# A change to a kernel

A Trainium2 kernel in Tile. Each change is traced through the code before it is run; then its result is given, and at the end why.

## The inputs

From the reference program:

~~~python
D_MODEL = 1024
BATCH = 1
SEQ = 1024
DEPTH = 1
MIX_WIDTH = D_MODEL
SB_WIDTH = MIX_WIDTH // 2
SB_HEAD_DIM = 64
SB_HEADS = SB_WIDTH // SB_HEAD_DIM
HG_WIDTH = MIX_WIDTH - SB_WIDTH
HG_HEAD_DIM = 128
HG_HEADS = HG_WIDTH // HG_HEAD_DIM
D_FF = 2816
Q_BLOCK = 128
HG_CHUNK = 64
EPS = 1e-6
IN_WIDTHS = (SB_WIDTH, SB_WIDTH, SB_WIDTH, HG_WIDTH, HG_WIDTH, HG_WIDTH, HG_WIDTH)
IN_COLS = sum(IN_WIDTHS)
IN_SPLITS = tuple(int(s) for s in np.cumsum(IN_WIDTHS)[:-1])
kernel_name = "hybrid_stickbreak_hgrn2_macaron"
_drawn_inputs = setup_inputs
def setup_inputs(seed: int = 0) -> dict:
    key = jax.random.key(seed)
    ks = jax.random.split(key, 20)
    f32 = jnp.float32
    def normal(k, shape, scale):
        return jax.random.normal(k, shape, f32) * scale
    def gain(k, shape):
        return 1.0 + 0.02 * jax.random.normal(k, shape, f32)
    return {
        "x": jax.random.normal(ks[0], (BATCH, SEQ, D_MODEL), f32),
        "ffn1_norm": gain(ks[1], (DEPTH, D_MODEL)),
        "ffn1_w_gate": normal(ks[2], (DEPTH, D_MODEL, D_FF), D_MODEL ** -0.5),
        "ffn1_w_up": normal(ks[3], (DEPTH, D_MODEL, D_FF), D_MODEL ** -0.5),
        "ffn1_w_down": normal(ks[4], (DEPTH, D_FF, D_MODEL), D_FF ** -0.5),
        "mix_norm": gain(ks[5], (DEPTH, D_MODEL)),
        "w_in": normal(ks[6], (DEPTH, D_MODEL, IN_COLS), D_MODEL ** -0.5),
        "sb_out_norm": gain(ks[7], (DEPTH, SB_WIDTH)),
        "hg_lower_bound_logits": normal(ks[8], (DEPTH + 1, HG_WIDTH), 0.1),
        "hg_out_norm": gain(ks[9], (DEPTH, HG_WIDTH)),
        "w_out": normal(ks[10], (DEPTH, MIX_WIDTH, D_MODEL), MIX_WIDTH ** -0.5),
        "ffn2_norm": gain(ks[11], (DEPTH, D_MODEL)),
        "ffn2_w_gate": normal(ks[12], (DEPTH, D_MODEL, D_FF), D_MODEL ** -0.5),
        "ffn2_w_up": normal(ks[13], (DEPTH, D_MODEL, D_FF), D_MODEL ** -0.5),
        "ffn2_w_down": normal(ks[14], (DEPTH, D_FF, D_MODEL), D_FF ** -0.5),
        "final_norm": gain(ks[15], (D_MODEL,)),
    }
def setup_inputs(seed=0):
    import zlib
    import numpy as np
    out = dict(_drawn_inputs(seed))
    spreads = {}
    factors = {'ffn1_norm': 5.615,
     'mix_norm': 3.328,
     'sb_out_norm': 5.211,
     'hg_lower_bound_logits': 8.0,
     'hg_out_norm': 8.0,
     'ffn2_norm': 8.0,
     'final_norm': 2.863}
    for name, (base, spread) in spreads.items():
        noise = np.random.default_rng([zlib.crc32(name.encode()), seed]).standard_normal(out[name].shape)
        drawn = base * np.exp(spread * noise) if base else spread * noise
        out[name] = __import__('jax').numpy.asarray(drawn.astype(out[name].dtype))
    for name, factor in factors.items():
        out[name] = (out[name] * factor).astype(out[name].dtype)
    return out
~~~

## The kernel

This version passes the check below.

~~~python
from contextlib import ExitStack, nullcontext
import concourse.bass as bass
from concourse import mybir
from concourse.masks import make_identity
from concourse._compat import with_exitstack
F32 = mybir.dt.float32
F32R = mybir.dt.float32r
BF16 = mybir.dt.bfloat16
U8 = mybir.dt.uint8
AF = mybir.ActivationFunctionType
ALU = mybir.AluOpType
P = 128
T = 1024
D = 1024
DFF = 2816
HALF = 512
NKC = D // P
NF = DFF // P
EPS = 1e-6
NEG = -1e30
@with_exitstack
def hybrid_layer(ctx: ExitStack, tc, xT, gains, wg1, wu1, wd1, w_in, lbl, w_out, wg2, wu2, wd2, outT):
    nc = tc.nc
    const = ctx.enter_context(tc.tile_pool(name="const", bufs=1))
    xp = ctx.enter_context(tc.tile_pool(name="xp", bufs=18))
    hp = ctx.enter_context(tc.tile_pool(name="hp", bufs=16))
    nrm = ctx.enter_context(tc.tile_pool(name="nrm", bufs=1))
    dram = ctx.enter_context(tc.tile_pool(name="spill", bufs=1, space=bass.MemoryType.DRAM))
    psn = ctx.enter_context(tc.tile_pool(name="psn", bufs=1, space=bass.MemoryType.PSUM))
    def halves(hf):
        return slice(hf * HALF, (hf + 1) * HALF)
    x = {}
    def load_x(src, hf, c):
        t = xp.tile([P, HALF], F32, tag="x", name=f"x_{c}_{hf}")
        nc.sync.dma_start(t, src)
        x[c, hf] = t
    gn = const.tile([P, 40], F32, name="gn")
    nc.scalar.dma_start(gn, gains)
    lb_in = const.tile([P, 2, 4], F32, name="lb_in")
    nc.scalar.dma_start(lb_in, lbl)
    eps = const.tile([P, 1], F32, name="eps")
    nc.vector.memset(eps, EPS)
    over_d = const.tile([P, 1], F32, name="over_d")
    nc.vector.memset(over_d, 1.0 / D)
    over_hg = const.tile([P, 1], F32, name="over_hg")
    nc.vector.memset(over_hg, 1.0 / 128)
    over_sb = const.tile([P, 2], F32, name="over_sb")
    nc.vector.memset(over_sb, 0.0)
    nc.vector.memset(over_sb[0:64, 0:1], 1.0 / 64)
    nc.vector.memset(over_sb[64:128, 1:2], 1.0 / 64)
    ident = const.tile([P, P], F32, name="ident")
    make_identity(nc, ident)
    ident_b = const.tile([P, P], BF16, name="ident_b")
    negm = const.tile([P, P], BF16, name="negm")
    masks = {m: const.tile([P, 64], U8, name=f"mask{m}") for m in (1, 2, 4, 8, 16)}
    lb = const.tile([P, 4], F32, name="lb")
    omlb = const.tile([P, 4], F32, name="omlb")
    def mixer_constants():
        nc.gpsimd.tensor_copy(ident_b, ident)
        nc.gpsimd.memset(negm, NEG)
        nc.gpsimd.affine_select(out=negm, in_=negm, pattern=[[-1, P]], compare_op=ALU.is_ge, fill=0.0,
                                base=0, channel_multiplier=1)
        with tc.tile_pool(name="mtmp", bufs=1) as mp:
            for m, mask in masks.items():
                t = mp.tile([P, 64], F32, tag="mtmp", name="mtmp")
                pat = [P // (2 * m), m]
                nc.gpsimd.memset(t, 1.0)
                nc.gpsimd.affine_select(out=t, in_=t, pattern=[[-2 * m, pat[0]], [0, m]],
                                        compare_op=ALU.is_ge, fill=0.0, base=-m, channel_multiplier=1)
                nc.gpsimd.affine_select(out=t, in_=t, pattern=[[2 * m, pat[0]], [0, m]],
                                        compare_op=ALU.is_ge, fill=0.0, base=2 * m - 1, channel_multiplier=-1)
                nc.gpsimd.tensor_copy(mask, t)
            lmax = mp.tile([P, 4], F32, name="lmax")
            lexp = mp.tile([P, 2, 4], F32, name="lexp")
            nc.vector.tensor_tensor(lmax, lb_in[:, 0], lb_in[:, 1], op=ALU.max)
            for r in range(2):
                nc.vector.tensor_tensor(lexp[:, r], lb_in[:, r], lmax, op=ALU.subtract)
            nc.scalar.activation(lexp, lexp, AF.Exp)
            nc.vector.tensor_tensor(lmax, lexp[:, 0], lexp[:, 1], op=ALU.add)
            nc.vector.reciprocal(lmax, lmax)
            nc.vector.tensor_tensor(lb, lexp[:, 0], lmax, op=ALU.mult)
            nc.vector.tensor_scalar(omlb, lb, -1.0, 1.0, op0=ALU.mult, op1=ALU.add)
    def split(dH, dL, src, eng=None):
        nc.scalar.copy(dH, src)
        (eng or nc.vector).tensor_tensor(dL, src, dH.bitcast(F32), op=ALU.subtract)
    def mm3(ps, w, a, first, last):
        nc.tensor.matmul(ps, lhsT=w[0], rhs=a[0], start=first, stop=False)
        nc.tensor.matmul(ps, lhsT=w[0], rhs=a[1], start=False, stop=False)
        nc.tensor.matmul(ps, lhsT=w[1], rhs=a[0], start=False, stop=last)
    class Weights:
        def __init__(self, stack, raw, units, width, raws=None):
            self.raw = raws or stack.enter_context(tc.tile_pool(name="raw", bufs=raw))
            self.unit = stack.enter_context(tc.tile_pool(name="unit", bufs=units))
            self.width = width
        def load(self, src):
            r = self.raw.tile([P, self.width], F32, tag="raw", name="raw")
            nc.sync.dma_start(r, src)
            H = self.unit.tile([P, self.width], F32R, tag="uH", name="uH")
            L = self.unit.tile([P, self.width], F32R, tag="uL", name="uL")
            split(H, L, r)
            return H, L
    sq_acc = {}
    def sq_accum(hf, c, eng=None, cols=slice(0, HALF)):
        if c == 0 and cols.start == 0:
            sq_acc[hf] = xp.tile([P, HALF], F32, tag="x", name="acc")
        acc = sq_acc[hf][:, cols]
        if c == 0:
            nc.scalar.activation(acc, x[c, hf][:, cols], AF.Square)
        else:
            s = nrm.tile([P, HALF], F32, tag="sq", name="sq", bufs=2)[:, cols]
            nc.scalar.activation(s, x[c, hf][:, cols], AF.Square)
            (eng or nc.vector).tensor_tensor(acc, acc, s, op=ALU.add)
    last_pe = {}
    def behind(when, k):
        names = [n for at, n in (when or {}).items() if k >= at]
        return tc.issue_after(last_pe[names[-1]]) if names else nullcontext()
    def rms_of(tiles):
        ps = psn.tile([P, HALF], F32, tag="pn", name="pn")
        at = 0
        for sumsq, sel, w in tiles:
            for i in range(sumsq.shape[-1] // P):
                last_pe["rms"] = nc.tensor.matmul(ps[:, at:at + w], lhsT=sumsq[:, i * P:(i + 1) * P], rhs=sel,
                                                  start=True, stop=True).ins
                at += w
        r = nrm.tile([P, 24], F32, tag="rs", name="rs", bufs=2)
        nc.scalar.activation(r[:, :at], ps[:, :at], AF.Sqrt, bias=eps)
        nc.vector.reciprocal(r[:, :at], r[:, :at])
        return r[:, :at]
    def spread(r, w):
        ps = psn.tile([P, HALF], F32, tag="pn", name="pr")
        if w == 2:
            R = nrm.tile([P, 4, 2, 64], F32, tag="sq", name="R", bufs=2)
            nc.vector.tensor_copy(R, r.rearrange("p (i w) -> p i w", w=2).unsqueeze(3).broadcast_to([P, 4, 2, 64]))
            R = R.rearrange("p i w d -> p i (w d)")
        for i in range(r.shape[-1] // w):
            src = r[:, i:i + 1].broadcast_to([P, P]) if w == 1 else R[:, i]
            last_pe["spread"] = nc.tensor.transpose(ps[:, i * P:(i + 1) * P], src, ident).ins
        return ps
    def row_rstd(hf, cols=slice(0, HALF)):
        return spread(rms_of([(sq_acc[hf][:, cols], over_d, 1)]), 1)[:, :cols.stop - cols.start]
    h = {}
    def gain_h(hf, c, g0):
        g = gn[:, g0 + c:g0 + c + 1]
        H = hp.tile([P, HALF], F32R, tag="hH", name="hH")
        L = hp.tile([P, HALF], F32R, tag="hL", name="hL")
        nc.scalar.mul(H, x[c, hf], g)
        nc.vector.scalar_tensor_tensor(L, x[c, hf], g, H.bitcast(F32), op0=ALU.mult, op1=ALU.subtract)
        h[c, hf] = (H, L)
    rstd = {}
    def keep_rstd(hf, pool):
        rstd[hf] = pool.tile([P, HALF], F32, tag="rstd", name="rstd", bufs=2)
        nc.scalar.copy(rstd[hf], row_rstd(hf))
    def norm_h(hf, g0, cols=slice(0, HALF), eng=None):
        r = row_rstd(hf, cols)
        yield
        for c in range(NKC):
            if cols.start == 0:
                h[c, hf] = [hp.tile([P, HALF], F32R, tag=n, name=n) for n in ("hH", "hL")]
            t = xp.tile([P, HALF], F32, tag="x", name="hf")[:, cols]
            nc.vector.scalar_tensor_tensor(t, x[c, hf][:, cols], gn[:, g0 + c:g0 + c + 1], r,
                                           op0=ALU.mult, op1=ALU.mult)
            split(h[c, hf][0][:, cols], h[c, hf][1][:, cols], t, eng(c) if eng else None)
    def sqrt_table():
        t = nrm.tile([P, 1], F32, tag="one", name="one")
        nc.scalar.activation(t, eps, AF.Sqrt)
    def ffn(wg, wu, wd, order, prepare, on_x, on_half, pieces, after=None):
        with ExitStack() as st:
            W = Weights(st, 3, 6, 1024)
            ap = st.enter_context(tc.tile_pool(name="ap", bufs=2))
            ps_gu = st.enter_context(tc.tile_pool(name="ps_gu", bufs=2, space=bass.MemoryType.PSUM))
            ps_dn = st.enter_context(tc.tile_pool(name="ps_dn", bufs=3, space=bass.MemoryType.PSUM))
            def gate_up(G, U, hf, when=None):
                ps = ps_gu.tile([P, 2, HALF], F32, tag="gu", name="gu")
                for k in range(NKC):
                    cs = slice(k * P, (k + 1) * P)
                    with behind(when, k):
                        for i, w in enumerate((G, U)):
                            mm3(ps[:, i], (w[0][:, cs], w[1][:, cs]), h[k, hf], k == 0, k == NKC - 1)
                s = ap.tile([P, HALF], F32, tag="silu", name="silu")
                nc.vector.tensor_tensor(s, ps[:, 0], rstd[hf], op=ALU.mult)
                nc.scalar.activation(s, s, AF.Silu)
                a = ap.tile([P, HALF], F32, tag="act", name="act")
                nc.vector.tensor_tensor(a, ps[:, 1], rstd[hf], op=ALU.mult)
                nc.vector.tensor_tensor(a, s, a, op=ALU.mult)
                H = ap.tile([P, HALF], F32R, tag="aH", name="aH", bufs=5)
                L = ap.tile([P, HALF], F32R, tag="aL", name="aL", bufs=5)
                split(H, L, a)
                return H, L
            def down(Ds, As, hf, on_x, cols=slice(0, HALF)):
                for c in range(NKC):
                    ps = ps_dn.tile([P, HALF], F32, tag="dn", name="dn")[:, cols]
                    cs = slice(c * P, (c + 1) * P)
                    for i, (w, a) in enumerate(zip(Ds, As)):
                        mm3(ps, (w[0][:, cs], w[1][:, cs]), (a[0][:, cols], a[1][:, cols]), i == 0, i == len(Ds) - 1)
                    xt = x[c, hf][:, cols]
                    done = nc.vector.scalar_tensor_tensor(xt, ps, 0.5, xt, op0=ALU.mult, op1=ALU.add)
                    if on_x is not None:
                        with tc.issue_after(done.ins):
                            on_x(hf, c, cols)
            for f0 in range(0, NF, 2):
                last = f0 + 2 >= NF
                A = {}
                GU = []
                for f in (f0, f0 + 1):
                    if f == 0:
                        GU.append(prepare(lambda: (W.load(wg[0]), W.load(wu[0])), ap))
                    else:
                        GU.append((W.load(wg[f]), W.load(wu[f])))
                    if not last:
                        for hf in order:
                            A[f, hf] = gate_up(*GU[-1], hf)
                Ds = [W.load(wd[f]) for f in (f0, f0 + 1)]
                if not last:
                    for hf in order:
                        down(Ds, [A[f, hf] for f in (f0, f0 + 1)], hf, None)
                    if f0 == 0 and after is not None:
                        after()
                    continue
                one, two = order
                As = [gate_up(*gu, one) for gu in GU]
                down(Ds, As, one, on_x)
                As = [gate_up(*GU[0], two)]
                for _ in on_half(one, slice(0, HALF)):
                    pass
                As.append(gate_up(*GU[1], two, {3: "rms", 7: "spread"}))
                sqrt_table()
                for cols in pieces:
                    down(Ds, As, two, on_x, cols)
                    for _ in on_half(two, cols):
                        pass
    def first_h(load, pool):
        load_x(xT[0, :, halves(0)], 0, 0)
        G, U = load()
        for hf in range(2):
            for c in range(NKC):
                if hf + c > 0:
                    load_x(xT[c, :, halves(hf)], hf, c)
                gain_h(hf, c, 0)
                sq_accum(hf, c, nc.gpsimd)
            keep_rstd(hf, pool)
        return G, U
    xs = dram.tile([NKC, P, T], F32, name="xs")
    def spill(hf, c, cols):
        sq_accum(hf, c, None, cols)
        nc.sync.dma_start(xs[c, :, hf * HALF + cols.start:hf * HALF + cols.stop], x[c, hf][:, cols])
    def first_norm(hf, cols):
        return norm_h(0, 8, cols, lambda c: nc.gpsimd) if hf == 0 else ()
    ffn(wg1, wu1, wd1, (0, 1), first_h, spill, first_norm, [slice(0, HALF)], mixer_constants)
    QS, KS, VI, QG, FG, GG = 0, 8, 16, 32, 40, 48
    o = {}
    def head_norms(items):
        tiles = []
        for ot, rec, gcol, gate in items:
            s = nrm.tile([P, HALF], F32, tag="sq", name="sqo", bufs=2)
            nc.scalar.activation(s, ot, AF.Square)
            tiles.append((s, over_hg, 1) if rec else (s, over_sb, 2))
        r = rms_of(tiles)
        at = 0
        for (ot, rec, gcol, gate), (_, _, w) in zip(items, tiles):
            ps = spread(r[:, at:at + 4 * w], w)
            at += 4 * w
            nc.vector.scalar_tensor_tensor(ot, ot, gn[:, gcol:gcol + 1], ps, op0=ALU.mult, op1=ALU.mult)
            if gate is not None:
                nc.vector.tensor_tensor(ot, ot, gate, op=ALU.mult)
    with ExitStack() as mix:
        W = Weights(mix, 3, 5, 512)
        psm = mix.enter_context(tc.tile_pool(name="psm", bufs=2, space=bass.MemoryType.PSUM))
        mx = ExitStack()
        mp = mx.enter_context(tc.tile_pool(name="mp", bufs=2))
        def project(unit, when=None):
            ws = [W.load(w_in[unit + i]) for i in range(2)]
            for hf in range(2):
                ps = psm.tile([P, HALF], F32, tag="pj", name="pj")
                for k in range(NKC):
                    cs = slice((k % 4) * P, (k % 4 + 1) * P)
                    with behind(when, k + NKC * hf):
                        mm3(ps, [w[:, cs] for w in ws[k // 4]], h[k, hf], k == 0, k == NKC - 1)
                yield hf, ps
        def project_qk(unit, scale, out, when=None):
            for hf, ps in project(unit, when):
                H = mp.tile([P, HALF], F32R, tag="qkH", name="qkH", bufs=5)
                L = mp.tile([P, HALF], F32R, tag="qkL", name="qkL", bufs=5)
                if scale == 1.0:
                    split(H, L, ps)
                else:
                    nc.scalar.mul(H, ps, scale)
                    nc.vector.scalar_tensor_tensor(L, ps, scale, H.bitcast(F32), op0=ALU.mult, op1=ALU.subtract)
                out.append((H, L))
                yield
        def project_vi(p, vs, vg):
            ws = [W.load(w_in[VI + 4 * p + i]) for i in range(4)]
            for b2 in range(4):
                ps = psm.tile([P, 2, 256], F32, tag="pj", name="pv")
                for i in range(2):
                    b = 2 * b2 + i
                    ts = slice((b % 4) * P, (b % 4 + 1) * P)
                    for k in range(NKC):
                        cs = slice((k % 2) * 256, (k % 2 + 1) * 256)
                        H, L = h[k, b // 4]
                        mm3(ps[:, i], (H[:, ts], L[:, ts]), [w[:, cs] for w in ws[k // 2]], k == 0, k == NKC - 1)
                if b2 % 2 == 0:
                    vs.append([xp.tile([P, 4, P], F32R, tag="x", name=n) for n in ("vH", "vL")])
                half = slice(2 * (b2 % 2), 2 * (b2 % 2) + 2)
                split(vs[-1][0][:, half], vs[-1][1][:, half], ps[:, :, 0:P])
                t = mp.tile([P, 2, P], F32, tag="vg", name="vg", bufs=5)
                nc.scalar.copy(t, ps[:, :, P:256])
                vg += [t[:, 0], t[:, 1]]
                yield
        def stick(q, k, rows, j):
            out = {}
            H, L = q[j // 4]
            qc = slice((j % 4) * P, (j % 4 + 1) * P)
            carry = None
            for kh in range(j // 4, 2):
                b0 = max(j, 4 * kh)
                n = (4 * kh + 4 - b0) * P
                nw = max(n, 256)
                z0 = nw - n
                kc = slice(HALF - nw, HALF)
                kH, kL = k[kh]
                z = psm.tile([P, HALF], F32, tag="z", name="z")
                diag = carry is None
                nc.tensor.matmul(z[:, :nw], lhsT=H[rows, qc], rhs=kH[rows, kc], start=True, stop=False)
                nc.tensor.matmul(z[:, :nw], lhsT=H[rows, qc], rhs=kL[rows, kc], start=False, stop=False)
                nc.tensor.matmul(z[:, :nw], lhsT=L[rows, qc], rhs=kH[rows, kc], start=False, stop=not diag)
                if diag:
                    nc.tensor.matmul(z[:, z0:z0 + P], lhsT=ident_b, rhs=negm, start=False, stop=True)
                rest = mp.tile([P, HALF], F32, tag="rest", name="rest")
                beta = mp.tile([P, HALF], F32, tag="beta", name="beta", bufs=5)
                nc.scalar.activation(rest[:, :n], z[:, z0:nw], AF.Sigmoid, scale=-1.0)
                nc.scalar.activation(beta[:, :n], z[:, z0:nw], AF.Sigmoid)
                nc.vector.tensor_tensor_scan(rest[:, :n], rest[:, :n], rest[:, :n],
                                             1.0 if diag else carry, ALU.mult, ALU.bypass)
                nc.vector.tensor_tensor(beta[:, 1:n], beta[:, 1:n], rest[:, :n - 1], op=ALU.mult)
                if not diag:
                    nc.vector.tensor_tensor(beta[:, 0:1], beta[:, 0:1], carry, op=ALU.mult)
                carry = rest[:, n - 1:n]
                for b in range(b0, 4 * kh + 4):
                    out[b] = beta[:, (b - b0) * P:(b - b0 + 1) * P]
            return out
        def attend(p, q, k, vs, hfs=(0, 1)):
            for hf in hfs:
                ot = xp.tile([P, HALF], F32, tag="x", name="o_sb")
                ov = ot.rearrange("p (q j t) -> p q j t", q=2, j=2)
                for a in range(2):
                    rows = slice(64 * a, 64 * a + 64)
                    po = psm.tile([P, HALF], F32, tag="po", name="po", bufs=1)
                    for qp in (2 * hf, 2 * hf + 1):
                        w0 = stick(q, k, rows, 2 * qp)
                        w1 = stick(q, k, rows, 2 * qp + 1)
                        for m in range(qp, 4):
                            tp = psm.tile([P, HALF], F32, tag="tp", name="tp")
                            H = mp.tile([P, HALF], F32R, tag="wH", name="wH")
                            L = mp.tile([P, HALF], F32R, tag="wL", name="wL")
                            for i in range(2):
                                b = 2 * m + i
                                if b > 2 * qp:
                                    nc.tensor.transpose(tp[:, 256 * i:256 * i + P], w1[b], ident)
                                nc.tensor.transpose(tp[:, 256 * i + P:256 * i + 256], w0[b], ident)
                            lo = P if m == qp else 0
                            if m == qp:
                                nc.gpsimd.memset(H[:, :P].bitcast(F32), 0.0)
                                nc.gpsimd.memset(L[:, :P].bitcast(F32), 0.0)
                            split(H[:, lo:], L[:, lo:], tp[:, lo:])
                            for i in range(2):
                                b = 2 * m + i
                                mm3(po[:, (qp % 2) * 256:(qp % 2) * 256 + 256], [v[:, b % 4] for v in vs[b // 4]],
                                    (H[:, 256 * i:256 * i + 256], L[:, 256 * i:256 * i + 256]),
                                    m == qp and i == 0, m == 3 and i == 1)
                    pv = po.rearrange("p (q j t) -> p q j t", q=2, j=2)
                    nc.scalar.copy(ov[rows, :, 0], pv[rows, :, 1])
                    nc.vector.tensor_copy(ov[rows, :, 1], pv[rows, :, 0])
                o[2 * p, hf] = ot
        def half_tile(tag, **kw):
            return mp.tile([P, HALF], F32, tag=tag, name=tag, **kw)
        def project_silu(unit, tag):
            out = []
            for hf, ps in project(unit):
                s = half_tile("sgm", bufs=1)
                nc.scalar.activation(s, ps, AF.Sigmoid)
                out.append(half_tile(tag))
                nc.vector.tensor_tensor(out[hf], s, ps, op=ALU.mult)
            return out
        def project_fk(p):
            F, K = [], []
            for hf, ps in project(FG + 2 * p):
                s = half_tile("sgm", bufs=1)
                nc.scalar.activation(s, ps, AF.Sigmoid)
                F.append(half_tile("F"))
                K.append(half_tile("K"))
                nc.vector.tensor_scalar(F[hf], s, omlb[:, p:p + 1], lb[:, p:p + 1], op0=ALU.mult, op1=ALU.add)
                nc.vector.tensor_scalar(K[hf], F[hf], -1.0, 1.0, op0=ALU.mult, op1=ALU.add)
            return F, K
        def scan_half(F, K, Q):
            tots = half_tile("tots")
            tot = {1: F}
            at, m = 0, 1
            while m < P:
                n = HALF // (2 * m)
                tot[2 * m] = tots[:, at:at + n]
                at += n
                v = tot[m].rearrange("p (b w) -> p b w", w=2)
                nc.vector.tensor_tensor(tot[2 * m], v[:, :, 0], v[:, :, 1], op=ALU.mult)
                m *= 2
            sc = mp.tile([P, 4, P], F32, tag="sc", name="sc")
            ps = psm.tile([P, 4, P], F32, tag="z", name="sc_ps")
            for i in range(4):
                c = slice(i * P, (i + 1) * P)
                nc.tensor.matmul(ps[:, i], lhsT=K[:, c], rhs=Q[:, c], start=True, stop=True)
            nc.vector.tensor_tensor(sc, ps, ident.unsqueeze(1).broadcast_to([P, 4, P]), op=ALU.mult)
            nc.vector.tensor_tensor(Q, Q, F, op=ALU.mult)
            m = 1
            while m < P:
                nb = P // (2 * m)
                Qv = Q.rearrange("p (c b w m) -> p c b w m", c=4, w=2, m=m)[:, :, :, 0, :]
                sv = sc.rearrange("p c (b w m) -> p c b w m", w=2, m=m)[:, :, :, 0, :]
                ps = psm.tile([P, 4, nb, m], F32, tag="z", name="sc_ps")
                for i in range(4):
                    nc.tensor.matmul(ps[:, i], lhsT=K[:, i * P:(i + 1) * P], rhs=Qv[:, i], start=True, stop=True)
                if m < 32:
                    mask = masks[m].rearrange("p (b m) -> p b m", m=m).unsqueeze(1).broadcast_to([P, 4, nb, m])
                    nc.vector.copy_predicated(sv, mask, ps)
                else:
                    for b in range(nb):
                        rows = slice(2 * m * b + m, 2 * m * b + 2 * m)
                        nc.scalar.copy(sv[rows, :, b], ps[rows, :, b])
                na = HALF // (2 * m)
                tv = tot[m].rearrange("p (b w) -> p b w", w=2)
                qv = Q.rearrange("p (b w m) -> p b w m", w=2, m=m)[:, :, 0, :]
                kv = K.rearrange("p (b w m) -> p b w m", w=2, m=m)[:, :, 1, :]
                nc.vector.tensor_tensor(qv, qv, tv[:, :, 1].unsqueeze(2).broadcast_to([P, na, m]), op=ALU.mult)
                nc.gpsimd.tensor_tensor(kv, kv, tv[:, :, 0].unsqueeze(2).broadcast_to([P, na, m]), op=ALU.mult)
                m *= 2
            return sc, tot[P]
        def out_half(p, hf, K, Q, sc, tot, vg, later):
            kT = mp.tile([P, 4, P], F32, tag="kT", name="kT", bufs=1)
            ps = psm.tile([P, 4, P], F32, tag="tp", name="kT_ps")
            for i in range(4):
                nc.tensor.transpose(ps[:, i], K[:, i * P:(i + 1) * P], ident)
            nc.scalar.copy(kT, ps)
            S = mp.tile([P, 4, P], F32, tag="S", name="S")
            last = 1 if hf == 0 else 0
            ps = psm.tile([P, 4, P], F32, tag="tp", name="kv_ps")
            for i in range(3, last - 1, -1):
                nc.tensor.matmul(ps[:, i], lhsT=kT[:, i], rhs=vg[4 * hf + i], start=True, stop=True)
            before = later
            state = {3: later}
            for i in range(3, last - 1, -1):
                if before is None:
                    nc.vector.tensor_copy(S[:, i], ps[:, i])
                else:
                    nc.vector.scalar_tensor_tensor(S[:, i], before, tot[:, i:i + 1], ps[:, i],
                                                   op0=ALU.mult, op1=ALU.add)
                before = S[:, i]
                state[i - 1] = before
            po = psm.tile([P, 4, P], F32, tag="tp", name="oh_ps")
            for i in range(3, -1, -1):
                s = state[i]
                nc.tensor.matmul(po[:, i], lhsT=vg[4 * hf + i], rhs=sc[:, i], start=True, stop=s is None)
                if s is not None:
                    nc.tensor.matmul(po[:, i], lhsT=s, rhs=Q[:, i * P:(i + 1) * P], start=False, stop=True)
            ot = xp.tile([P, HALF], F32, tag="x", name="o_hg")
            nc.scalar.copy(ot, po)
            o[2 * p + 1, hf] = ot
            return state.get(-1)
        q, k, vs, vg = [], [], [], []
        first = [project_qk(QS, 0.125, q), project_qk(KS, 1.0, k, {0: "rms", 4: "spread"})]
        next(first[0])
        steps = norm_h(1, 8, eng=lambda c: nc.gpsimd if c % 2 else nc.vector)
        next(steps)
        next(first[1])
        list(steps)
        for g in first:
            list(g)
        list(project_vi(0, vs, vg))
        for p in range(4):
            attend(p, q, k, vs)
            if p == 3:
                head_norms([(o[2 * p, hf], False, 24 + p, None) for hf in range(2)])
            F, K = project_fk(p)
            Q = project_silu(QG + 2 * p, "Q")
            scans = {hf: scan_half(F[hf], K[hf], Q[hf]) for hf in (1, 0)}
            gate = project_silu(GG + 2 * p, "F")
            if p < 3:
                q, k, vs_, vg_ = [], [], [], []
                list(project_qk(QS + 2 * p + 2, 0.125, q))
                list(project_qk(KS + 2 * p + 2, 1.0, k))
            state = None
            for hf in (1, 0):
                state = out_half(p, hf, K[hf], Q[hf], *scans[hf], vg, state)
                if p == 3:
                    head_norms([(o[2 * p + 1, hf], True, 28 + p, gate[hf])])
            if p < 3:
                head_norms([(o[2 * p, hf], False, 24 + p, None) for hf in range(2)] +
                           [(o[2 * p + 1, hf], True, 28 + p, gate[hf]) for hf in (1, 0)])
                vs, vg = vs_, vg_
                list(project_vi(p + 1, vs, vg))
        mixed = {}
        def mix_in(c, hf):
            H = hp.tile([P, HALF], F32R, tag="hH", name="mH")
            L = hp.tile([P, HALF], F32R, tag="hL", name="mL")
            split(H, L, o[c, hf])
            mixed[c, hf] = (H, L)
        def project_out(part, c, hf, w):
            ps = psm.tile([P, HALF], F32, tag="pj", name="wo")
            for k in range(4):
                cs = slice(k * P, (k + 1) * P)
                mm3(ps, (w[0][:, cs], w[1][:, cs]), mixed[4 * part + k, hf], k == 0, k == 3)
            nc.vector.tensor_tensor(x[c, hf], ps, x[c, hf], op=ALU.add)
        for c in range(6):
            for hf in (1, 0):
                mix_in(c, hf)
        for hf in (1, 0):
            for c in range(NKC):
                load_x(xs[c, :, halves(hf)], hf, c)
        for c in range(NKC):
            w = W.load(w_out[2 * c])
            for hf in (1, 0):
                project_out(0, c, hf, w)
        for c in range(6, NKC):
            for hf in (1, 0):
                mix_in(c, hf)
        mx.close()
        W2 = Weights(mix, 0, 8, 512, W.raw)
        ws = [W2.load(w_out[2 * c + 1]) for c in range(NKC)]
        for hf in (1, 0):
            for c in range(NKC):
                project_out(1, c, hf, ws[c])
                gain_h(hf, c, 16)
                sq_accum(hf, c)
    def second_rstd(load, pool):
        GU = load()
        for hf in (1, 0):
            keep_rstd(hf, pool)
        return GU
    def finish(hf, cols):
        r = row_rstd(hf, cols)
        yield
        for c in range(NKC):
            xt = x[c, hf][:, cols]
            nc.vector.scalar_tensor_tensor(xt, xt, gn[:, 32 + c:33 + c], r, op0=ALU.mult, op1=ALU.mult)
            nc.sync.dma_start(outT[c, :, hf * HALF + cols.start:hf * HALF + cols.stop], xt)
    ffn(wg2, wu2, wd2, (1, 0), second_rstd,
        lambda hf, c, cols: sq_accum(hf, c, nc.gpsimd if hf == 0 and cols.start == 0 else None, cols), finish,
        [slice(0, 256), slice(256, HALF)])
def kernel(**inputs):
    import numpy as np
    import concourse.bacc as bacc
    import concourse.tile as tile
    from concourse.bass_utils import run_bass_kernel_spmd
    a = {k: np.asarray(v) for k, v in inputs.items()}
    def cols(w):
        n = w.shape[1] // P
        return np.ascontiguousarray(w.reshape(NKC, P, n, P).transpose(2, 1, 0, 3)).reshape(n, P, 1024)
    def half_units(u):
        return np.ascontiguousarray(u.reshape(-1, P, 2, 512).transpose(0, 2, 1, 3)).reshape(-1, P, 512)
    def wide(v, i):
        vi = np.stack([v.reshape(4, 2, P, 4, P), i.reshape(4, 2, P, 4, P)], axis=4)
        return np.ascontiguousarray(vi.transpose(3, 0, 2, 1, 4, 5)).reshape(16, P, 512)
    def vec(v):
        return v.reshape(-1, P).T
    w_in = a["w_in"][0]
    parts = [w_in[:, 512 * i:512 * (i + 1)] for i in range(7)]
    w_out = a["w_out"][0].reshape(2, 4, P, D).transpose(1, 0, 2, 3).reshape(D, D)
    arrays = {
        "in_x_dram": np.ascontiguousarray(a["x"][0][::-1].T).reshape(NKC, P, T),
        "in_gains_dram": np.ascontiguousarray(np.concatenate(
            [vec(a["ffn1_norm"][0]), vec(a["mix_norm"][0]), vec(a["ffn2_norm"][0]), vec(a["sb_out_norm"][0]),
             vec(a["hg_out_norm"][0]), vec(a["final_norm"])], axis=1)),
        "in_wg1_dram": cols(a["ffn1_w_gate"][0]),
        "in_wu1_dram": cols(a["ffn1_w_up"][0]),
        "in_wd1_dram": np.ascontiguousarray(a["ffn1_w_down"][0]).reshape(NF, P, D),
        "in_w_in_dram": np.concatenate([half_units(cols(parts[0])), half_units(cols(parts[1])),
                                        wide(parts[2], parts[5])] + [half_units(cols(parts[i])) for i in (3, 4, 6)]),
        "in_lb_dram": np.ascontiguousarray(a["hg_lower_bound_logits"].reshape(2, 4, P).transpose(2, 0, 1)),
        "in_w_out_dram": half_units(cols(w_out)),
        "in_wg2_dram": cols(a["ffn2_w_gate"][0]),
        "in_wu2_dram": cols(a["ffn2_w_up"][0]),
        "in_wd2_dram": np.ascontiguousarray(a["ffn2_w_down"][0]).reshape(NF, P, D),
    }
    nc = bacc.Bacc("TRN2", target_bir_lowering=False, num_devices=1)
    args = [nc.dram_tensor(k, v.shape, mybir.dt.from_np(v.dtype), kind="ExternalInput").ap()
            for k, v in arrays.items()]
    args.append(nc.dram_tensor("out_0_dram", (NKC, P, T), F32, kind="ExternalOutput").ap())
    with tile.TileContext(nc, schedule_with_timeline_sim=True) as tc:
        hybrid_layer(tc, *args)
    r = run_bass_kernel_spmd(nc, [arrays], core_ids=[0])
    y = r.results[0]["out_0_dram"].reshape(D, T).T[::-1]
    return np.ascontiguousarray(y)[None]
~~~

## The check

Each version is built for the chip and then run in the instruction-level simulator with its race detector on. The run must end, and the outputs must be finite and agree with the reference within bounds. A version can fail by a data race, a semaphore race, a deadlock, NaN or inf, wrong values, a read of memory that it has not written, or a refusal by the build. The simulator fills memory that was never written with NaN and refuses most reads of bytes that still belong to an earlier tile. Tile gives a tile its slot at its first write; tiles of one tag take their slots in the order in which the code first writes them, while other ready work may be reordered; a deadlock over slots is found when the kernel is built.

## Change 1, to the kernel above

~~~diff
--- before.py
+++ after.py
@@ -38,13 +38,11 @@
     nc.scalar.dma_start(gn, gains)
     lb_in = const.tile([P, 2, 4], F32, name="lb_in")
     nc.scalar.dma_start(lb_in, lbl)
-    eps = const.tile([P, 1], F32, name="eps")
+    consts = const.tile([P, 5], F32, name="consts")
+    eps, over_d, over_hg, over_sb = consts[:, 0:1], consts[:, 1:2], consts[:, 2:3], consts[:, 3:5]
     nc.vector.memset(eps, EPS)
-    over_d = const.tile([P, 1], F32, name="over_d")
     nc.vector.memset(over_d, 1.0 / D)
-    over_hg = const.tile([P, 1], F32, name="over_hg")
     nc.vector.memset(over_hg, 1.0 / 128)
-    over_sb = const.tile([P, 2], F32, name="over_sb")
     nc.vector.memset(over_sb, 0.0)
     nc.vector.memset(over_sb[0:64, 0:1], 1.0 / 64)
     nc.vector.memset(over_sb[64:128, 1:2], 1.0 / 64)
@@ -107,7 +105,7 @@
         if c == 0:
             nc.scalar.activation(acc, x[c, hf][:, cols], AF.Square)
         else:
-            s = nrm.tile([P, HALF], F32, tag="sq", name="sq", bufs=2)[:, cols]
+            s = nrm.tile([P, HALF], F32, tag="sq", name="sq", bufs=1)[:, cols]
             nc.scalar.activation(s, x[c, hf][:, cols], AF.Square)
             (eng or nc.vector).tensor_tensor(acc, acc, s, op=ALU.add)
     last_pe = {}
@@ -129,7 +127,7 @@
     def spread(r, w):
         ps = psn.tile([P, HALF], F32, tag="pn", name="pr")
         if w == 2:
-            R = nrm.tile([P, 4, 2, 64], F32, tag="sq", name="R", bufs=2)
+            R = nrm.tile([P, 4, 2, 64], F32, tag="sq", name="R", bufs=1)
             nc.vector.tensor_copy(R, r.rearrange("p (i w) -> p i w", w=2).unsqueeze(3).broadcast_to([P, 4, 2, 64]))
             R = R.rearrange("p i w d -> p i (w d)")
         for i in range(r.shape[-1] // w):
@@ -148,7 +146,7 @@
         h[c, hf] = (H, L)
     rstd = {}
     def keep_rstd(hf, pool):
-        rstd[hf] = pool.tile([P, HALF], F32, tag="rstd", name="rstd", bufs=2)
+        rstd[hf] = pool.tile([P, HALF], F32, tag="c", name="rstd")
         nc.scalar.copy(rstd[hf], row_rstd(hf))
     def norm_h(hf, g0, cols=slice(0, HALF), eng=None):
         r = row_rstd(hf, cols)
@@ -163,35 +161,132 @@
     def sqrt_table():
         t = nrm.tile([P, 1], F32, tag="one", name="one")
         nc.scalar.activation(t, eps, AF.Sqrt)
-    def ffn(wg, wu, wd, order, prepare, on_x, on_half, pieces, after=None):
+    def ffn(wg, wu, wd, order, prepare, on_x, on_half, pieces, g0):
+        one, two = order
         with ExitStack() as st:
-            W = Weights(st, 3, 6, 1024)
-            ap = st.enter_context(tc.tile_pool(name="ap", bufs=2))
-            ps_gu = st.enter_context(tc.tile_pool(name="ps_gu", bufs=2, space=bass.MemoryType.PSUM))
-            ps_dn = st.enter_context(tc.tile_pool(name="ps_dn", bufs=3, space=bass.MemoryType.PSUM))
-            def gate_up(G, U, hf, when=None):
-                ps = ps_gu.tile([P, 2, HALF], F32, tag="gu", name="gu")
-                for k in range(NKC):
-                    cs = slice(k * P, (k + 1) * P)
-                    with behind(when, k):
-                        for i, w in enumerate((G, U)):
-                            mm3(ps[:, i], (w[0][:, cs], w[1][:, cs]), h[k, hf], k == 0, k == NKC - 1)
-                s = ap.tile([P, HALF], F32, tag="silu", name="silu")
-                nc.vector.tensor_tensor(s, ps[:, 0], rstd[hf], op=ALU.mult)
-                nc.scalar.activation(s, s, AF.Silu)
-                a = ap.tile([P, HALF], F32, tag="act", name="act")
-                nc.vector.tensor_tensor(a, ps[:, 1], rstd[hf], op=ALU.mult)
-                nc.vector.tensor_tensor(a, s, a, op=ALU.mult)
-                H = ap.tile([P, HALF], F32R, tag="aH", name="aH", bufs=5)
-                L = ap.tile([P, HALF], F32R, tag="aL", name="aL", bufs=5)
+            hx = st.enter_context(tc.tile_pool(name="hx", bufs=12))
+            raws = st.enter_context(tc.tile_pool(name="raw", bufs=3))
+            unit = st.enter_context(tc.tile_pool(name="unit", bufs=4))
+            ap = st.enter_context(tc.tile_pool(name="ap", bufs=6))
+            acc = st.enter_context(tc.tile_pool(name="acc", bufs=7, space=bass.MemoryType.PSUM))
+            def bank():
+                return acc.tile([P, HALF], F32, tag="acc", name="acc")
+            def vec():
+                return ap.tile([P, HALF], F32, tag="c", name="c")
+            def load(src):
+                r = raws.tile([P, 2 * HALF], F32, tag="raw", name="raw")
+                nc.sync.dma_start(r, src)
+                return r
+            def entry(src, pool=None):
+                p, tH, tL = (hx, "bH", "bL") if pool is hx else (unit, "uH", "uL")
+                H = p.tile([P, HALF], F32R, tag=tH, name=tH)
+                L = p.tile([P, HALF], F32R, tag=tL, name=tL)
+                split(H, L, src)
+                return H, L
+            def cols4(e, k):
+                return [t[:, k % 4 * P:(k % 4 + 1) * P] for t in e]
+            def finish_act(a):
+                H = ap.tile([P, HALF], F32R, tag="aH", name="aH", bufs=4)
+                L = ap.tile([P, HALF], F32R, tag="aL", name="aL", bufs=4)
                 split(H, L, a)
                 return H, L
-            def down(Ds, As, hf, on_x, cols=slice(0, HALF)):
+            B = {}
+            def plain_mm(ps, e, hf, k):
+                mm3(ps, cols4(e[k // 4], k), h[k, hf], k == 0, k == NKC - 1)
+            def plain_out(ps, hf):
+                s = vec()
+                nc.vector.tensor_tensor(s, ps[0], rstd[hf], op=ALU.mult)
+                nc.scalar.activation(s, s, AF.Silu)
+                a = vec()
+                nc.vector.tensor_tensor(a, ps[1], rstd[hf], op=ALU.mult)
+                nc.vector.tensor_tensor(a, s, a, op=ALU.mult)
+                return finish_act(a)
+            def normal(t, c, hf):
+                nc.vector.scalar_tensor_tensor(t, x[c, hf], gn[:, g0 + c:g0 + c + 1], rstd[hf],
+                                               op0=ALU.mult, op1=ALU.mult)
+            def block(name, k, src, eng=None):
+                p, tH, tL = (hx, "bH", "bL") if name in ("11", "21", "22") else (hp, "hH", "hL")
+                B[name, k] = [p.tile([P, HALF], F32R, tag=t, name=t) for t in (tH, tL)]
+                split(*B[name, k], src, eng)
+            raw = {}
+            def blocks_one():
                 for c in range(NKC):
-                    ps = ps_dn.tile([P, HALF], F32, tag="dn", name="dn")[:, cols]
-                    cs = slice(c * P, (c + 1) * P)
-                    for i, (w, a) in enumerate(zip(Ds, As)):
-                        mm3(ps, (w[0][:, cs], w[1][:, cs]), (a[0][:, cols], a[1][:, cols]), i == 0, i == len(Ds) - 1)
+                    name, k = ("11", "21")[c // 4], c % 4
+                    raw[name, k] = hp.tile([P, HALF], F32, tag="hH" if c < 4 else "hL", name="b" + name)
+                    normal(raw[name, k], c, one)
+                    block(name, k, raw[name, k])
+            def blocks_two():
+                def less(o, a, b):
+                    nc.gpsimd.tensor_tensor(o, a, b, op=ALU.subtract)
+                for k in range(4):
+                    b11, b21 = raw["11", k], raw["21", k]
+                    b12, b22 = [xp.tile([P, HALF], F32, tag="x", name=n) for n in ("b12", "b22")]
+                    normal(b12, k, two)
+                    normal(b22, k + 4, two)
+                    less(b11, b12, b11)
+                    block("1", k, b11)
+                    less(b12, b22, b12)
+                    block("22", k, b22)
+                    less(b22, b22, b11)
+                    block("2", k, b22)
+                    block("3", k, b12, nc.gpsimd)
+                    less(b21, b21, b22)
+                    block("4", k, b21, nc.gpsimd)
+            def combine(r0, r1):
+                a11, a12, a21, a22 = r0[:, :HALF], r0[:, HALF:], r1[:, :HALF], r1[:, HALF:]
+                tt = nc.gpsimd.tensor_tensor
+                e = {"11": entry(a11), "12": entry(a12), "22": entry(a22)}
+                tt(a22, a21, a22, op=ALU.add)
+                tt(a21, a11, a21, op=ALU.subtract)
+                tt(a11, a22, a11, op=ALU.subtract)
+                e["s2"] = entry(a11)
+                tt(a12, a12, a11, op=ALU.subtract)
+                e["s3"] = entry(a21)
+                e["s1"] = entry(a22)
+                e["s4"] = entry(a12)
+                return e
+            def seven(r0, r1, done):
+                e = combine(r0, r1)
+                def product(a, b):
+                    ps = bank()
+                    for k in range(4):
+                        mm3(ps, cols4(e[a], k), B[b, k], k == 0, k == 3)
+                    return ps
+                def add(out, a, ps):
+                    nc.vector.tensor_tensor(out, a, ps, op=ALU.add)
+                u2, c11, u3, c21 = [vec() for _ in range(4)]
+                nc.scalar.copy(u2, product("11", "11"))
+                add(c11, u2, product("12", "21"))
+                done((0, one), c11)
+                p4 = product("22", "4")
+                add(u2, u2, product("s2", "2"))
+                add(u3, u2, product("s3", "3"))
+                add(c21, u3, p4)
+                done((1, one), c21)
+                p5 = product("s1", "1")
+                add(u3, u3, p5)
+                done((1, two), u3)
+                add(u2, u2, p5)
+                add(u2, u2, product("s4", "22"))
+                done((0, two), u2)
+            def gate_up(f0):
+                S, As = {}, {}
+                def gate(key, t):
+                    nc.scalar.activation(t, t, AF.Silu)
+                    S[key] = t
+                def up(key, t):
+                    nc.vector.tensor_tensor(t, S[key], t, op=ALU.mult)
+                    As[key] = finish_act(t)
+                seven(load(wg[f0]), load(wg[f0 + 1]), gate)
+                seven(load(wu[f0]), load(wu[f0 + 1]), up)
+                return As
+            def down(Ds, As, hf, chunks, on_x=None, cols=slice(0, HALF), when=None):
+                for c in chunks:
+                    ps = bank()[:, cols]
+                    with behind(when, c):
+                        for i in range(2):
+                            w, a = cols4(Ds[i, c // 4], c), As[i, hf]
+                            mm3(ps, w, (a[0][:, cols], a[1][:, cols]), i == 0, i == 1)
                     xt = x[c, hf][:, cols]
                     done = nc.vector.scalar_tensor_tensor(xt, ps, 0.5, xt, op0=ALU.mult, op1=ALU.add)
                     if on_x is not None:
@@ -199,59 +294,94 @@
                             on_x(hf, c, cols)
             for f0 in range(0, NF, 2):
                 last = f0 + 2 >= NF
-                A = {}
-                GU = []
-                for f in (f0, f0 + 1):
-                    if f == 0:
-                        GU.append(prepare(lambda: (W.load(wg[0]), W.load(wu[0])), ap))
-                    else:
-                        GU.append((W.load(wg[f]), W.load(wu[f])))
-                    if not last:
+                if f0 == 0:
+                    def first_weights(i, u, src):
+                        r = vec()
+                        nc.sync.dma_start(r, src[i][:, u * HALF:(u + 1) * HALF])
+                        return entry(r, hx if i else None)
+                    GU = prepare(first_weights, ap)
+                    As = {}
+                    for hf in order:
+                        if hf == one and prepare is first_h:
+                            ps = {i: (bank(), bank()) for i in range(2)}
+                            for i, ks in ((0, (0, 1)), (1, (0, 1)), (0, (2,)), (1, (2,)), (0, (3,)), (1, (3,)),
+                                          (0, (4,)), (1, (4,)), (0, (5,)), (1, (5,)), (0, (6, 7)), (1, (6, 7))):
+                                for k in ks:
+                                    for m in range(2):
+                                        plain_mm(ps[i][m], GU[i][m], hf, k)
+                            for i in range(2):
+                                As[i, hf] = plain_out(ps[i], hf)
+                        else:
+                            for i in range(2):
+                                ps = (bank(), bank())
+                                for k in range(NKC):
+                                    for m in range(2):
+                                        plain_mm(ps[m], GU[i][m], hf, k)
+                                As[i, hf] = plain_out(ps, hf)
+                        if hf == one:
+                            blocks_one()
+                    blocks_two()
+                else:
+                    As = gate_up(f0)
+                rs = [load(wd[f0 + i]) for i in range(2)]
+                Ds = {(i, u): entry(rs[i][:, u * HALF:(u + 1) * HALF]) for u in range(2) for i in range(2)}
+                if not last:
+                    for u in range(2):
                         for hf in order:
-                            A[f, hf] = gate_up(*GU[-1], hf)
-                Ds = [W.load(wd[f]) for f in (f0, f0 + 1)]
-                if not last:
-                    for hf in order:
-                        down(Ds, [A[f, hf] for f in (f0, f0 + 1)], hf, None)
-                    if f0 == 0 and after is not None:
-                        after()
+                            down(Ds, As, hf, range(4 * u, 4 * u + 4))
                     continue
-                one, two = order
-                As = [gate_up(*gu, one) for gu in GU]
-                down(Ds, As, one, on_x)
-                As = [gate_up(*GU[0], two)]
-                for _ in on_half(one, slice(0, HALF)):
+                sqrt_table()
+                down(Ds, As, one, range(NKC), on_x)
+                steps = on_half(one, slice(0, HALF))
+                when = {2: "rms", 4: "spread"}
+                next(steps)
+                down(Ds, As, two, range(NKC), on_x, pieces[0], when)
+                list(steps)
+                for cols in pieces[1:]:
+                    steps = on_half(two, pieces[0])
+                    next(steps)
+                    down(Ds, As, two, range(NKC), on_x, cols, {3: "rms", 5: "spread"})
+                    list(steps)
+                for _ in on_half(two, pieces[-1]):
                     pass
-                As.append(gate_up(*GU[1], two, {3: "rms", 7: "spread"}))
-                sqrt_table()
-                for cols in pieces:
-                    down(Ds, As, two, on_x, cols)
-                    for _ in on_half(two, cols):
-                        pass
-    def first_h(load, pool):
-        load_x(xT[0, :, halves(0)], 0, 0)
-        G, U = load()
-        for hf in range(2):
-            for c in range(NKC):
-                if hf + c > 0:
-                    load_x(xT[c, :, halves(hf)], hf, c)
-                gain_h(hf, c, 0)
-                sq_accum(hf, c, nc.gpsimd)
-            keep_rstd(hf, pool)
-        return G, U
+    mixer_constants()
+    def first_h(weights, pool):
+        GU = {}
+        def part(u):
+            for i in range(2):
+                for m, src in enumerate((wg1, wu1)):
+                    GU.setdefault((i, m), []).append(weights(i, u, src))
+                if u == 0 and i == 0:
+                    chunk(0, 1)
+        def chunk(hf, c):
+            load_x(xT[c, :, halves(hf)], hf, c)
+            gain_h(hf, c, 0)
+            sq_accum(hf, c, nc.gpsimd)
+        chunk(0, 0)
+        part(0)
+        chunk(0, 2)
+        chunk(0, 3)
+        part(1)
+        for c in range(4, NKC):
+            chunk(0, c)
+        keep_rstd(0, pool)
+        for c in range(NKC):
+            chunk(1, c)
+        keep_rstd(1, pool)
+        return [[GU[i, m] for m in range(2)] for i in range(2)]
     xs = dram.tile([NKC, P, T], F32, name="xs")
     def spill(hf, c, cols):
         sq_accum(hf, c, None, cols)
         nc.sync.dma_start(xs[c, :, hf * HALF + cols.start:hf * HALF + cols.stop], x[c, hf][:, cols])
     def first_norm(hf, cols):
-        return norm_h(0, 8, cols, lambda c: nc.gpsimd) if hf == 0 else ()
-    ffn(wg1, wu1, wd1, (0, 1), first_h, spill, first_norm, [slice(0, HALF)], mixer_constants)
+        return norm_h(0, 8, cols, lambda c: nc.gpsimd if c % 2 else nc.vector) if hf == 0 else ()
+    ffn(wg1, wu1, wd1, (0, 1), first_h, spill, first_norm, [slice(0, HALF)], 0)
     QS, KS, VI, QG, FG, GG = 0, 8, 16, 32, 40, 48
     o = {}
     def head_norms(items):
         tiles = []
         for ot, rec, gcol, gate in items:
-            s = nrm.tile([P, HALF], F32, tag="sq", name="sqo", bufs=2)
+            s = mp.tile([P, HALF], F32, tag="sqo", name="sqo", bufs=1)
             nc.scalar.activation(s, ot, AF.Square)
             tiles.append((s, over_hg, 1) if rec else (s, over_sb, 2))
         r = rms_of(tiles)
@@ -528,8 +658,8 @@
                 project_out(1, c, hf, ws[c])
                 gain_h(hf, c, 16)
                 sq_accum(hf, c)
-    def second_rstd(load, pool):
-        GU = load()
+    def second_h(weights, pool):
+        GU = [[[weights(i, u, src) for u in range(2)] for src in (wg2, wu2)] for i in range(2)]
         for hf in (1, 0):
             keep_rstd(hf, pool)
         return GU
@@ -540,9 +670,9 @@
             xt = x[c, hf][:, cols]
             nc.vector.scalar_tensor_tensor(xt, xt, gn[:, 32 + c:33 + c], r, op0=ALU.mult, op1=ALU.mult)
             nc.sync.dma_start(outT[c, :, hf * HALF + cols.start:hf * HALF + cols.stop], xt)
-    ffn(wg2, wu2, wd2, (1, 0), second_rstd,
+    ffn(wg2, wu2, wd2, (1, 0), second_h,
         lambda hf, c, cols: sq_accum(hf, c, nc.gpsimd if hf == 0 and cols.start == 0 else None, cols), finish,
-        [slice(0, 256), slice(256, HALF)])
+        [slice(0, 256), slice(256, HALF)], 16)
 def kernel(**inputs):
     import numpy as np
     import concourse.bacc as bacc
~~~

### Trace

1. The hunks in order.
 - `consts` [P,5] replaces four small const tiles; the old names become column slices.
 - `sq` and `R` in `nrm` go from `bufs=2` to `bufs=1`.
 - `rstd` moves to tag `"c"` of the `ap` pool.
 - `ffn` is rewritten: pools `hx` (12), `raw` (3), `unit` (4), `ap` (6) and `acc` (7 PSUM banks). The first pair of f is computed plainly; later pairs go through `seven` with seven products. Data blocks sit in `hx` tags `bH`/`bL` and in `hp` tags `hH`/`hL`.
 - `mixer_constants()` is called before the first `ffn`; `first_h` is re-ordered by chunk.
 - `sqo` moves to the pool `mp`, tag `"sqo"`, `bufs=1`.
 - `second_h` replaces `second_rstd`; both calls pass `g0` (0 and 16).

2. `consts`: are all columns written before use? `memset(eps, ...)`, `over_d`, `over_hg`, `over_sb` cover columns 0, 1, 2 and 3:5. Rows 0:64 and 64:128 of `over_sb` are overwritten after the zero fill. All starts are multiples of 4 bytes. This closes.

3. `sqo` with one slot: with four items, each `s` is written before `rms_of(tiles)` appears in the code. Does the second square wait for ever? It waits for the first tile's four matmuls, and those need only that tile and the `pn` bank, so they are ready and can move ahead. Four items on two slots, as before the change, already required this. The name `mp` in `head_norms` is the variable of `hybrid_layer`, bound before the first call, and `mx.close()` comes after the last. Closed.

4. SBUF in the `ffn` phase, in bytes per partition.
 - `xp` 18*2048 = 36864; `hp` 32*2048 = 65536; `hx` 24*2048 = 49152.
 - `raw` 3*4096 = 12288; `unit` 8*2048 = 16384; `ap` (6+4+4)*2048 = 28672. Subtotal 208896.
 - `nrm`: 2048 + 2*96 + 32 = 2272.
 - `const`: 160 + 32 + 32 + 512 + 256 + 256 + 5*64 + 32 + 32 = 1632.
 - Total 212800. The Trainium skill's page on SBUF gives about 208 KiB usable on trn2, 212992 bytes. It fits by 192 bytes, provided "about" is exact. PSUM: 7 `acc` banks and 1 `pn` bank make 8.

5. Tag `"c"`, 6 slots. In `first_h` eight raw half-units pass through and free after `split`; then `rstd[0]` and `rstd[1]` stay, and `plain_out` uses two at a time. In `gate_up`, the gate call leaves 4 tiles in `S`. The up call writes `u2`, `c11` (6 in all). `done((0, one), c11)` frees `S[0, one]` and `c11` before `u3` and `c21` are needed. Closed.

6. `unit`, 4 slots, 7 entries written 11, 12, 22, s2, s3, s1, s4. Products consume them in that same order, so s3 gets the slot of 11. The sums in `combine` run on GpSimd over SBUF tiles only, so the rule that GpSimd cannot touch PSUM is kept. Closed.

7. `hx`, 12 slots: `GU[1]` takes 4 (two m, two u). `blocks_one` adds "11" and "21", 8 more, reaching 12. The four "22" blocks come after the plain products of `two` free `GU[1]`. Final holding 12. Closed.

8. `xp`, 18 slots: 16 x tiles, plus two `acc` tiles freed after `rms_of`. `b12` and `b22` of each k take those two and free before the next k. Closed.

9. `hp`, 16 slots per tag, unchanged by the diff. The 16 `h` tiles fill both tags; those of `one` free after its plain products, those of `two` after theirs. `blocks_one` puts raw tiles there: `tag="hH" if c < 4 else "hL"`, so four "11" raws go to `hH` and four "21" raws to `hL`. `blocks_two` then adds an H and an L for "1", "2", "3", "4" at each k.
 - k = 0, `hL`, all `h` freed: 4 raws, then 1, 2, 3, 4 give 8; raw 0 then frees, leaving 7.
 - k = 2: 2 raws and 8 blocks, then four more give 14; raw 2 frees, leaving 13.
 - k = 3: 1 raw and 12 blocks; the L tiles of "1", "2", "3" bring 16. The L of "4" would be the seventeenth.

10. Has the raw of k = 3 freed by then? The lines are `less(b21, b21, b22)` and `block("4", k, b21, nc.gpsimd)`. In `split`, the first write of L is `tensor_tensor(dL, src, dH.bitcast(F32), op=ALU.subtract)` with `src` equal to `b21`. `b21` is the `hL` tile itself. Its release depends on all accessors, this subtraction included. The subtraction needs a free `hL` slot before it can be issued. So it waits on its own completion.

11. Is `hH` the same? `b11` is last read by `less(b22, b22, b11)` before block "2". At block "4" of k = 3, `hH` holds 15 blocks and needs the sixteenth, so it fits. Only `hL` overflows.

12. Can another of the 15 `hL` tiles free first by reordering? `B["1", k]` to `B["4", k]` are read by `product` in every later f0 up to 20, so their releases need those passes to finish. In the first `seven`, `p4 = product("22", "4")` needs `B["4", 3]`. Its result feeds `add(c21, u3, p4)`, the first write of `c21`. The following `"c"` tiles are first written after `c21` in code order, so the second `seven` cannot write its `u2`. No pass can complete, and no block tile frees. The question follows through to a cycle.

13. The remaining places, briefly. The seven products: `c11` is product 11 plus product 12·21; the others sum through `u2`, `u3` and `p5`, and keys (i, hf) match `As[i, hf]` in `down`. `behind(when, c)` uses keys 2 and 4, set by `next(steps)` running `row_rstd` earlier. Nothing here precedes the fault.

14. Weighing: the `hL` shortage is a count independent of schedule, 17 live tiles on 16 slots, with the seventeenth's writer reading the one tile that could free. The build meets it while allocating slots. The tight SBUF sum is the only rival for an earlier refusal, and it fits. The forecast is a deadlock over slots in `blocks_two` at k = 3 of the first `ffn`.

Verdict before the run: it deadlocks (chance of passing: 4 in 100).

### Result

The version deadlocked.

~~~text
DeadlockException: Deadlock detected!
Tile hL_772 (needed by I-774, InstTensorTensor from kernel.py::83) is waiting for a slot of tag 'hL' (without tag= or offset=, a tile's tag is its name) of pool 'hp' (bufs=16); all of that tag's slots are held by b21_537, hL_669, hL_679, hL_683, hL_688, hL_697, hL_707, hL_711, hL_716, hL_725, hL_735, hL_739, hL_744, hL_753, hL_763, hL_767.
Tile acc_1166 (needed by I-1167, InstMatmult from kernel.py::85) is waiting for a slot of tag 'acc' (without tag= or offset=, a tile's tag is its name) of pool 'acc' (bufs=7); all of that tag's slots are held by acc_1035, acc_1051, acc_1106, acc_1120, acc_1139, acc_1152, acc_992.
Tile uH_1098 (needed by I-1100, InstTensorCopy from kernel.py::82) is waiting for a slot of tag 'uH' (without tag= or offset=, a tile's tag is its name) of pool 'unit' (bufs=4); all of that tag's slots are held by uH_1078, uH_1090, uH_1094, uH_935.
Tile raw_1373 (needed by I-1374, InstDMACopy from kernel.py::178) is waiting for a slot of tag 'raw' (without tag= or offset=, a tile's tag is its name) of pool 'raw' (bufs=3); all of that tag's slots are held by raw_1066, raw_1225, raw_1227.
If the tiles on a line above must be live at the same time, raise bufs= for their tag or give some of them another tag.
  line 715, in kernel: with tile.TileContext(nc, schedule_with_timeline_sim=True) as tc:
~~~

## Trying a fix

Steps 9 and 10 found it: hL_772, waiting at I-774, is the L of `B["4", 3]`, and b21_537, the source of that subtraction, holds one of the 16 `hL` slots beside fifteen block tiles. The difference should go into `b22`, which lies outside `hp`.

~~~diff
--- before.py
+++ after.py
@@ -231,6 +231,6 @@
                     block("2", k, b22)
                     block("3", k, b12, nc.gpsimd)
-                    less(b21, b21, b22)
-                    block("4", k, b21, nc.gpsimd)
+                    less(b22, b21, b22)
+                    block("4", k, b22, nc.gpsimd)
             def combine(r0, r1):
                 a11, a12, a21, a22 = r0[:, :HALF], r0[:, HALF:], r1[:, :HALF], r1[:, HALF:]
~~~

The last reader of `b21` becomes the subtraction into `b22`, so its slot frees before the sixteenth block L is written. Block "2" has read `b22` by then, and the value stays B21 minus the old `b22`. `hL` peaks at 16, and `xp` stays at 18 with `b22` held slightly longer. A remaining risk is a slot cycle in a later phase that the first one hid. Chance of passing: 80 in 100.

The patched version passed the check.

The pass confirms that the slot cycle is gone and that the outputs agree with the reference; the tight SBUF sum and the later phases held too. The patched version was not run on a chip. The patch cures the fault. It adds an order: the subtraction must follow block "2"'s reads of `b22`, whose `xp` slot stays held until block "4" is split. No other printed `split` has this slip.

## Why change 1 failed

The rule that decides the case is that a tile takes its slot at its first write and yields it only after its last access. The first half is in the check's text; the second holds because Tile makes a tile's release depend on all its accessors. An instruction that first writes one tile while reading the holder whose slot it needs therefore can never start. Before the change, no source passed to `split` was an `hH` or `hL` tile.

On a chip. The build stops while the instructions are being ordered, so no program exists and nothing reaches a chip.

The trace in hindsight. The verdict was right, for the right cause. Steps 9 and 10 decided it, and step 11's count for `hH` holds as well. Step 4 rested on "about 208 KiB" being exact. The patched version differs only in two lines of `blocks_two`, so it carries the same pools, the single `sqo` slot and the same product sums; its pass bears out, for the check, the conclusions of steps 3, 4 and 13. Step 13 named only the keys 2 and 4; the second piece of the last `ffn` uses the keys 3 and 5. No second fault showed.

To carry over. When temporaries share a tag with long-lived tiles, count the slots at every trip, the last included. Where they are full, check whether the release that the next first write needs waits, directly or through other instructions, on that same write. Here the writing instruction itself reads the tile that has to be released.
